# A change to a kernel

A Trainium2 kernel in raw Bass. Each change is traced through the code before it is run; then its result is given, and at the end why.

## The inputs

From the reference program:

~~~python
D_MODEL = 1024
BATCH = 1
SEQ = 256
DEPTH = 2
CHUNK = 64
Q_BLOCK = 128
N_MIXERS = 3
EPS = 1e-6
RET_HEADS = 4
RET_DK = D_MODEL
RET_DV = 2 * D_MODEL
RET_HK = RET_DK // RET_HEADS
RET_HV = RET_DV // RET_HEADS
RET_IN = 2 * RET_DK + 2 * RET_DV
ROPE_BASE = 10000.0
FOX_HEADS = 16
FOX_HD = 64
FOX_W = FOX_HEADS * FOX_HD
FOX_IN = 4 * FOX_W + FOX_HEADS
FOX_FORGET_BIAS = 2.0
GLA_HEADS = 4
GLA_DK = D_MODEL // 2
GLA_DV = D_MODEL
GLA_HK = GLA_DK // GLA_HEADS
GLA_HV = GLA_DV // GLA_HEADS
GLA_RANK = 16
GLA_TAU = 16.0
GLA_IN = 2 * GLA_DK + 2 * GLA_DV + GLA_RANK
MAX_POS_OFFSET = 100000
DEPTH_2 = 1
ATTN_WIDTH = D_MODEL // 2
ATTN_HEADS = 8
ATTN_HEAD_DIM = ATTN_WIDTH // ATTN_HEADS
DILATED_PAIRS = ((128, 1), (512, 4), (2048, 16))
ATTN_BLOCK = 128
ROPE_THETA = 10000.0
HGRN_WIDTH = D_MODEL - ATTN_WIDTH
HGRN_EXPAND = 128
HGRN_HEADS = HGRN_WIDTH // HGRN_EXPAND
HGRN_CHUNK = 16
MIX_WIDTH = ATTN_WIDTH + HGRN_WIDTH
NORM_EPS = 1e-6
_drawn_inputs = setup_inputs
def setup_inputs(seed=0):
    out = dict(first_inputs(seed))
    for name, value in second_inputs(seed + 1).items():
        if name != "x":
            out[name + "_2"] = value
    return out
def setup_inputs(seed=0):
    import zlib
    import numpy as np
    out = dict(_drawn_inputs(seed))
    spreads = {}
    factors = {'norm_g': 4.666,
     'fox_b_f': 3.889,
     'fox_q_gain': 8.0,
     'fox_k_gain': 8.0,
     'final_g': 4.754,
     'norm1_w_2': 4.29,
     'hgrn_norm_w_2': 6.869,
     'norm2_w_2': 4.286,
     'final_norm_w_2': 2.716}
    for name, (base, spread) in spreads.items():
        noise = np.random.default_rng([zlib.crc32(name.encode()), seed]).standard_normal(out[name].shape)
        drawn = base * np.exp(spread * noise) if base else spread * noise
        out[name] = __import__('jax').numpy.asarray(drawn.astype(out[name].dtype))
    for name, factor in factors.items():
        out[name] = (out[name] * factor).astype(out[name].dtype)
    return out
~~~

## The kernel

This version passes the check below. Parts that the changes do not touch are left out, as marked.

~~~python
from contextlib import ExitStack
import concourse.bass as bass
import numpy as np
from concourse import mybir
P = 128
D = 1024
S = 256
EPS = 1e-6
FF = 2816
NEG = -1.0e30
F32 = mybir.dt.float32
F32R = mybir.dt.float32r
# ... lines 13 to 56 left out
class Signals(dict):
    def __init__(self, make):
        self.make = make
    def __missing__(self, name):
        self[name] = s = self.make(name)
        return s
class Once:
    def __init__(self, eng):
        self.eng, self.passed = eng, {}
    def wait_ge(self, sem, n):
        if n > self.passed.get(id(sem), 0):
            self.passed[id(sem)] = n
            self.eng.wait_ge(sem, n)
NR, NH, UW = 8, 3, 1024
FIRST_FOX, AHEAD = 64, (42, 44, 46, 48)
def rows_of(W, c0, w, k0, nk):
    return W[k0 * P:(k0 + nk) * P, c0:c0 + w].rearrange("(k p) n -> p k n", p=P)
def weight_stream(mod_w, W0, ret_w_out, W1, fox_w_out, W2, w_out2, WG, w_down):
    def chunk(W, c0):
        return [("w", [(rows_of(W, c0, 512, k, 2), 0)], 512) for k in range(0, 8, 2)]
    def outer(W, nk, columns=(0, 1)):
        ks = list(range(0, nk, 2))
        front = [("w", [(rows_of(W, 512 * c, 512, k, 2), 0)], 512) for k in ks[:-2] for c in columns]
        return front + [("w", [(rows_of(W, c, 512, k, 2), 0)], 512) for c in (0, 512) for k in ks[-2:]]
    def mod(layer, k, c0):
        return ("mod", [(rows_of(mod_w[layer], c0, D, k, 1), 0)], D, layer, k, c0)
    out = []
    for k in range(0, 8, 2):
        out += [("w", [(rows_of(W0, 2048, 1024, k + i, 1), 0)], 1024) for i in range(2)]
# ... lines 86 to 91 left out
    after = (-1, 0, 1, 2, 3, 6, 9, 13, 16, 18, 20, 23, 25, 27, 30, 32, 34, 35, 36, 38, 39, 40, 41, 42)
    fox = [u for c in range(8) for u in chunk(W1, 512 * c)]
    for n in range(-1, len(main)):
        if n >= 0:
            out.append(main[n])
        out += [fox[j] + (FIRST_FOX + j,) for j in range(4) if AHEAD[j] == n]
# ... lines 98 to 126 left out
def program(nc, x_in, c_in, pos_in, mod_w, mod_b, norm_g, ret_w_in, ret_w_out, fox_w_in, fox_b_f,
            fox_q_gain, fox_k_gain, fox_w_out, final_g, norm1_w, w_in2, lb_logits, hgrn_nw, w_out2,
            norm2_w, w_gate_up, w_down, final_nw, consts, out):
    with ExitStack() as ctx:
        def sb(name, shape, dt=F32):
            return ctx.enter_context(nc.sbuf_tensor(name, shape, dt))
        sig = Signals(lambda name: ctx.enter_context(nc.semaphore(name)))
        raw = sb("raw", [P, NR, UW])
        whi = sb("whi", [P, NH, UW], F32R)
        wlo = sb("wlo", [P, NH, UW], F32R)
        ahi = sb("ahi", [P, 30, S], F32R)
        alo = sb("alo", [P, 30, S], F32R)
        x = sb("x", [P, 2, D])
        acc = sb("acc", [P, 3 * D])
        gate = sb("gate", [P, 2, D])
        head = sb("head", [P, C_DEC])
        idf = head[:, C_ID:C_ID + 128]
        tri = head[:, C_TRI:C_TRI + 128]
        invf = head[:, C_INV:C_INV + 128]
        ones = sb("ones", [P, P])
        idb = sb("idb", [P, P], BF16)
        mdb = sb("mdb", [P, 2, P], BF16)
        rows = sb("rows", [P, P])
        cols = sb("cols", [P, 44])
        mbc = sb("mbc", [P, 16])
        mb1 = sb("mb1", [P, 8])
        cact = sb("cact", [P, 8])
        AB = sb("AB", [P, 2, 16])
        st = sb("st", [P, 80])
        with nc.sbuf_tensor("arena", [P, 13888], F32) as arena:
            pass
        arena_r = sb("arena_r", [P, 13888], F32R)
        rowc = sb("rowc", [8, P])
        n1f = sb("n1f", [P, 8])
        lbs = sb("lbs", [P, 2, 4])
        posi = sb("posi", [P, 2], I32)
        posf = sb("posf", [P, 2])
        gains = sb("gains", [P, 2])
        selb = sb("selb", [P, 16], BF16)
        cparts = sb("cparts", [P, 2, 112], BF16)
        cumT = sb("cumT", [P, S], BF16)
        bf = sb("bf", [P, 16])
        fz = sb("fz", [P, 4, 32])
        spare = sb("spare", [P, 1])
        G = [ctx.enter_context(nc.psum_tensor(f"G{i}", [P, 512], F32)) for i in range(4)]
        T = [ctx.enter_context(nc.psum_tensor(f"T{i}", [P, 512], F32)) for i in range(4)]
        Z = G + T
# ... lines 174 to 178 left out
        g_col = cols[:, 0:16].rearrange("p (a k) -> p a k", a=2)
# ... lines 180 to 188 left out
        def sums_of(k, a):
            return (G[a] if k == 0 else T[a] if k == 1 else T[2 + k % 2])[:, 256 + a:257 + a]
# ... lines 191 to 199 left out
        ST = region(10240, 1536).rearrange("p (h n) -> p h n", h=4)
# ... lines 201 to 238 left out
        in_turn = [u for u in range(len(made_in_order)) if not FIRST_FOX <= u < FIRST_FOX + 4]
# ... lines 240 to 244 left out
        own_tiles = {FIRST_FOX + j: [arena_r[:, at:at + 1024] for at in ats]
# ... lines 246 to 273 left out
        def _(e):
# ... lines 275 to 318 left out
            def keep_warm(n):
                for _ in range(n):
                    e.transpose(G[2][:, 0:P], idf, idf)
# ... lines 322 to 341 left out
            def own_rows(g, i, a):
                r0 = VECTOR_ROWS[g]
                for r in range(r0, 8):
                    e.matmul(sums_of(SUMMED[g][i], a), mod_tile(g)[:, a, r, i * P:(i + 1) * P], cact[:, r:r + 1], start=r == r0, stop=False)
            def other_rows(g, i, a):
                on_.wait_ge(sig["macc"], g + 1)
                return e.matmul(sums_of(SUMMED[g][i], a), macc[:, g % 2, a, i * P:(i + 1) * P], ones[:, 0:1], start=False, stop=True)
# ... lines 349 to 356 left out
            def first_sums(g, between=None):
# ... lines 358 to 364 left out
                d.then_inc(sig["sums"], 1)
                summed(g)
            def shift_scale(g):
                mod_landed(g)
                for i, k in enumerate(SUMMED[g]):
# ... lines 370 to 372 left out
                    d.then_inc(sig["sums"], 1)
                    summed(k)
            def rows_unit(u, k, columns=(0, 1)):
# ... lines 376 to 378 left out
                for c in columns:
                    wh, wl = hi[:, c * 512:(c + 1) * 512], lo[:, c * 512:(c + 1) * 512]
                    for m in range(2):
                        ah, al = ahi[:, k, m * P:(m + 1) * P], alo[:, k, m * P:(m + 1) * P]
                        o = G[2 * c + m][:, :]
# ... lines 384 to 418 left out
            def turn_qk(n):
                on_.wait_ge(sig["rope"], 4 * n + 4)
                t = bank(("qk", n), sig["qk"], n + 1)
                transposes(t, [qr[:, n % 2, i * P:(i + 1) * P] for i in range(4)], "qk_turned")
            def scores(h):
                on_.wait_ge(sig["qk"], 6 + 2 * (h // 2))
                t = bank(("scores", h), sig["ST"], h + 1)
# ... lines 426 to 429 left out
                d.then_inc(sig["scores"], 1)
            u = 12
            for c in range(4):
                b = c % 2
                accs = pair(b)
                for k in range(4):
# ... lines 436 to 439 left out
                    elif c == 3:
                        scores(k - 2)
                for m in range(2):
                    freed(b, m, "rope", 4 * (2 * c + m) + 2)
            def weigh(h):
                on_.wait_ge(sig["vh"], 2 * h + 2)
                on_.wait_ge(sig["ST"], h + 1)
                t = bank(("weigh", h, 0), sig["normed"], 2 * h + 1)
                e.matmul(t[:, :], ST[:, h, 0:128], vh[:, h % 2, 0, :], start=True, stop=True).then_inc(sig["weigh"], 1)
                t = bank(("weigh", h, 1), sig["normed"], 2 * h + 2)
                e.matmul(t[:, :], ST[:, h, 128:256], vh[:, h % 2, 0, :], start=True, stop=False)
                e.matmul(t[:, :], ST[:, h, 256:384], vh[:, h % 2, 1, :], start=False, stop=True).then_inc(sig["weigh"], 1)
# ... lines 452 to 460 left out
            def left_on(h, k):
                left([on[:, h % 2, m, (k + i) * P:(k + i + 1) * P] for i in range(2) for m in range(2)],
                     8 + 4 * h + k, "gated", 2 * h + 2)
            def after_ss(part):
                if part == 0:
# ... lines 466 to 468 left out
                for j in range(4 * part, 4 * part + 4):
                    d = e.matmul(t[:, j:j + 1], acc[:, j * P:(j + 1) * P], ones[:, 0:1], start=True, stop=True)
                if part == 3:
                    d.then_inc(sig["cols1"], 1)
            def gate_rows(layer, item, sums):
                on_.wait_ge(sig["used"], item + 1)
                for n in range(2):
                    t = bank(("gate", layer, n), sig["gate"], 2 * layer + n + 1)
                    e.matmul(t[:, :], ones[:, :], sums[:, 512 * n:512 * n + 512], start=True, stop=True).then_inc(sig["gate_rows"], 1)
            def chunk_of(b, name, h, between):
                nonlocal u
                accs = pair(b)
                for k in range(4):
                    unit(u, accs, 2 * k, k == 0, k == 3)
                    u += 1
                    for f, *a in between[k]:
                        f(*a)
                for m in range(2):
                    freed(b, m, name, 2 * h + m + 1)
            chunk_of(0, "sg", 1, [[(weigh, 0)], [(turn_qk, 6)], [(turn_qk, 7)], [(scores, 2)]])
            chunk_of(1, "vh", 2, [[(scores, 3)], [(weigh, 1)], [(left_on, 0, 0)], [(left_on, 0, 2)]])
            chunk_of(0, "sg", 2, [[(weigh, 2)], [(left_on, 1, 0)], [(left_on, 1, 2)], []])
            chunk_of(1, "vh", 3, [[], [], [(left_on, 2, 0)], [(left_on, 2, 2)]])
            chunk_of(0, "sg", 3, [[(weigh, 3)], [], [], []])
# ... lines 493 to 566 left out
            for c in range(1, 4):
                b = c % 2
                accs = pair(b)
                for k in range(4):
# ... lines 571 to 581 left out
                    elif k in (1, 2):
# ... lines 583 to 585 left out
            def mask_first(t, m, off_mask):
                if m == 0:
                    e.matmul(t[:, :].rearrange("p (h n) -> p h n", h=4), idb[:, :], mdb[:, 1:2, :].to_broadcast([P, 4, P]), start=True, stop=False)
                elif off_mask:
# ... lines 590 to 594 left out
            def logits(name, groups, g, q, k, off_mask, sums=False):
# ... lines 596 to 603 left out
                if sums:
# ... lines 605 to 646 left out
            def attend(part):
                for what, g in steps[part]:
                    fox[what](g)
            accs = pair(0)
            for k in range(4):
# ... lines 652 to 655 left out
                elif k == 3:
# ... lines 657 to 746 left out
            for k in range(4):
# ... lines 748 to 752 left out
                elif k >= 2:
# ... lines 754 to 816 left out
            for n in range(4):
# ... lines 818 to 822 left out
                elif n >= 2:
# ... lines 824 to 874 left out
        def _(e):
# ... lines 876 to 878 left out
            def tt(o, a, b, op, name):
                e.tensor_tensor(o, a, b, op).then_inc(sig[name], 1)
            def ts(o, a, s1, s2, op0, op1, name):
                if op1 is None:
                    e.tensor_scalar(o, a, s1, None, op0).then_inc(sig[name], 1)
                else:
                    e.tensor_scalar(o, a, s1, s2, op0, op1).then_inc(sig[name], 1)
# ... lines 886 to 890 left out
            sums = {}
            def item():
# ... lines 893 to 896 left out
                if it[0] == "f":
                    on_.wait_ge(sig["narrow_hi"], 1)
                    tt(ahi[:, 29, P:2 * P], raw_tile(n), ahi[:, 29, 0:P].bitcast(F32), ALU.subtract, "used")
                    return
                if it[0] == "w":
                    hi, lo = tiles_of(unit_of[n])
                    on_.wait_ge(sig["hi"], made[unit_of[n]])
                    tt(lo, raw_tile(n), hi.bitcast(F32), ALU.subtract, "used")
# ... lines 905 to 908 left out
                if kind not in sums:
                    on_.wait_ge(sig["acc_in"], 48 if kind == (1, True) else 32)
                sums[kind] = n + 1
                on_.wait_ge(sig["used"], n)
                stt(o, raw_tile(n), col(cact, k), o, ALU.mult, ALU.add, "used")
            def ring_to(u):
                while done[0] <= item_of[u]:
                    item()
            def root(o, ss, n, name, at_, act_name, act_n):
                ts(o, ss, 1.0 / n, EPS, ALU.mult, ALU.add, name)
# ... lines 919 to 921 left out
            def mod_sums(g, r0, r1):
                raw0, o = mod_tile(g), macc[:, g % 2, :, 0:P * len(SUMMED[g])]
                on_.wait_ge(sig["cact"], 1)
                on_.wait_ge(sig["sums"], (0, 0, 1, 2, 4)[g])
                for r in range(r0, r1):
                    i, n = mod_in[g][r // 4 if len(SUMMED[g]) > 1 else 0]
                    on_.wait_ge(sig[f"mod_in{i}"], n)
                    on_.wait_ge(sig["mod_sum"], mod_n[0] if r else 0)
                    a = raw0[:, :, r, :]
                    last = r == VECTOR_ROWS[g] - 1
                    mod_n[0] += not last
                    if r == 0:
                        ts(o, a, col(cact, 0), None, ALU.mult, None, "mod_sum")
                    else:
                        stt(o, a, col(cact, r), o, ALU.mult, ALU.add, "macc" if last else "mod_sum")
            def modulated(k):
                on_.wait_ge(sig["sums"], k + 1)
                on_.wait_ge(sig["columns"], 3)
                tt(AB[:, 0, 8 + k:9 + k], sums_of(k, 0), mbc[:, k:k + 1], ALU.add, "mod0")
                ts(AB[:, 0, k:k + 1], sums_of(k, 1), mb1[:, k:k + 1], g_col[:, 0, k:k + 1], ALU.add, ALU.mult, "mod0")
            def x0_low(k):
                on_.wait_ge(sig["h_hi"], k + 1)
                tt(alo[:, k, :], stage0[:, k % 4, :], ahi[:, k, :].bitcast(F32), ALU.subtract, "x0")
            on_.wait_ge(sig["sq"], 2)
            ts(st[:, 0:2], st[:, 0:2], 1.0 / D, EPS, ALU.mult, ALU.add, "rms")
            on_.wait_ge(sig["rms_act"], 1)
            e.reciprocal(st[:, 0:2], st[:, 0:2]).then_inc(sig["rms"], 1)
            mod_sums(0, 0, 4)
            on_.wait_ge(sig["rows_turned"], 1)
            t = T[bank_of["rows"]]
            copy(cols[:, 0:44], t[:, 8:52], "columns")
            copy(mbc[:, :], t[:, 54:70], "columns")
            ts(mb1[:, :], t[:, 62:70], 1.0, None, ALU.add, None, "columns")
            modulated(0)
            ring_to(0)
            x0_low(0)
            copy(gains[:, 1:2], t[:, 53:54], "rows_read")
            ts(gains[:, 0:1], t[:, 52:53], 0.125, None, ALU.mult, None, "rows_read")
            tt(n1f[:, :], t[:, 70:78], n1_col, ALU.mult, "rows_read")
            mod_sums(1, 0, 4)
            ring_to(1)
            modulated(1)
            ring_to(2)
            x0_low(1)
            for g in (2, 3, 4):
                k, u = 2 * g - 2, 3 * g - 3
                mod_sums(g, 0, 4)
                ring_to(u - 1)
                mod_sums(g, 4, 7)
                ring_to(u)
                modulated(k)
                modulated(k + 1)
                x0_low(k)
                ring_to(u + 1)
                x0_low(k + 1)
            ring_to(11)
            tt(lbs[:, 0, :], lb_col[:, 0:4], lb_col[:, 4:8], ALU.subtract, "rows_read")
            def x_split(n, slot, k0, m, stage):
                p = SPLIT_ORDER.index(n)
                ms = slice(m * P, m * P + P)
                for z in range(2):
                    on_.wait_ge(sig["x_act"], 2 * p + z + 1)
                    copy(ahi[:, slot + k0 + 2 * z:slot + k0 + 2 * z + 2, ms], stage[:, (2 * p + z) % 4, :, :], "x_split")
                for z in range(2):
                    b = slot + k0 + 2 * z
                    on_.wait_ge(sig["x_split"], 4 * p + 1 + z)
                    tt(alo[:, b:b + 2, ms], stage[:, (2 * p + z) % 4, :, :], ahi[:, b:b + 2, ms].bitcast(F32), ALU.subtract, "x_split")
            stage1 = acc[:, 2048:3072].rearrange("p (z n s) -> p z n s", z=4, n=2)
            def rope(n, src):
                m = n % 2
                on_.wait_ge(sig["sincos"], 2)
                on_.wait_ge(sig["rope"], 4 * n)
                A = rot[:, 0, :].rearrange("p (b n) -> p b n", n=P)
                B = rot[:, 1, :].rearrange("p (b n) -> p b n", n=P)
                s = src[:, :].rearrange("p (b n) -> p b n", n=P)
                tt(A, s, bc(cs[:, 0, m, None, :], P, 4, P), ALU.mult, "rope")
                tt(B, s, bc(cs[:, 1, m, None, :], P, 4, P), ALU.mult, "rope")
                A4 = rot[:, 0, :].rearrange("p (h t n) -> p h t n", t=2, n=P)
                B4 = rot[:, 1, :].rearrange("p (h t n) -> p h t n", t=2, n=P)
                o = qr[:, n % 2, :].rearrange("p (h t n) -> p h t n", t=2, n=P)
                on_.wait_ge(sig["rope"], 4 * n + 2)
                on_.wait_ge(sig["qk_turned"], n - 1)
                tt(o[:, :, 0, :], A4[:, :, 0, :], B4[:, :, 1, :], ALU.subtract, "rope")
                tt(o[:, :, 1, :], B4[:, :, 0, :], A4[:, :, 1, :], ALU.add, "rope")
            def angles(part):
                BIG, PI = 12582912.0, 3.1415925
                if part == 0:
                    on_.wait_ge(sig["small_in"], 64)
                    copy(posf[:, :], posi[:, :], "posf")
                    on_.wait_ge(sig["small_in"], 64)
                    on_.wait_ge(sig["posf"], 1)
                    for m in range(2):
                        ts(tmp_r[:, m, :], invf, posf[:, m:m + 1], None, ALU.mult, None, "angle")
                    on_.wait_ge(sig["angle"], 2)
                    ts(tmp_k, tmp_r, 1.0 / (2 * np.pi), BIG, ALU.mult, ALU.add, "angle")
                    on_.wait_ge(sig["angle"], 3)
                    ts(tmp_k, tmp_k, BIG, None, ALU.subtract, None, "angle")
                elif part == 1:
                    for i, step in enumerate((6.28125, 1014 * 2.0 ** -19, 2 * np.pi - 6.28125 - 1014 * 2.0 ** -19)):
                        on_.wait_ge(sig["angle"], 4 + i)
                        stt(tmp_r, tmp_k, -step, tmp_r, ALU.mult, ALU.add, "angle")
                else:
                    on_.wait_ge(sig["angle"], 7)
                    ts(tmp_k, tmp_r, np.pi / 2, -2 * np.pi, ALU.is_gt, ALU.mult, "angle")
                    on_.wait_ge(sig["angle"], 8)
                    stt(tmp_k, tmp_r, np.pi / 2, tmp_k, ALU.add, ALU.add, "angle")
                    on_.wait_ge(sig["angle"], 9)
                    ts(tmp_r, tmp_r, PI, -PI, ALU.min, ALU.max, "angle")
                    ts(tmp_k, tmp_k, PI, -PI, ALU.min, ALU.max, "angle")
            def scored(h):
                on_.wait_ge(sig["dec_in"], 16)
                on_.wait_ge(sig["scores"], h + 1)
                tt(ST[:, h, :], T[bank_of["scores", h]][:, 0:384], dec[:, h, :], ALU.mult, "ST")
            u = 12
            ring_to(u)
            for part in range(3):
                angles(part)
            for c in range(4):
                for k in range(4):
                    ring_to(u + 2)
                    u += 1
                    if c == 3 and k >= 2:
                        scored(k - 2)
                on_.wait_ge(sig["g"], done_at[u - 1, 1])
                for m in range(2):
                    rope(2 * c + m, G[2 * (c % 2) + m])
            def weighed(h):
                on_.wait_ge(sig["normed"], 2 * h)
                for m in range(2):
                    t = T[bank_of["weigh", h, m]]
                    s6 = st[:, 8 + 6 * m:14 + 6 * m]
                    mv = st[:, 20 + 2 * m:22 + 2 * m]
                    at_ = 10 * h + 3 * m
                    on_.wait_ge(sig["weigh"], 2 * h + m + 1)
                    e.bn_stats(s6, t[:, :]).then_inc(sig["weigh_dve"], 1)
                    on_.wait_ge(sig["weigh_dve"], at_ + 1)
                    e.bn_aggr(mv, s6).then_inc(sig["weigh_dve"], 1)
                    on_.wait_ge(sig["weigh_dve"], at_ + 2)
                    ts(mv[:, 1:2], mv[:, 1:2], EPS, None, ALU.add, None, "weigh_dve")
                for m in range(2):
# ... lines 1062 to 1067 left out
            def left_low(slot):
# ... lines 1069 to 1071 left out
                tt(alo[:, slot:slot + 2, :], t2, ahi[:, slot:slot + 2, :].bitcast(F32), ALU.subtract, "left_lo")
            def after_ss():
                on_.wait_ge(sig["cols1"], 1)
                t = T[bank_of["ss1"]]
                copy(AB[:, 1, 8:16], t[:, 0:8], "mod1")
                stt(AB[:, 1, 0:8], t[:, 8:16], 1.0, g_col[:, 1, :], ALU.add, ALU.mult, "mod1")
            def gated(h):
                for m in range(2):
                    on_.wait_ge(sig["sg"], 2 * h + m + 1)
                    on_.wait_ge(sig["normed"], 2 * h + m + 1)
                    tt(on[:, h % 2, m, :], on[:, h % 2, m, :], sgr[:, m, :], ALU.mult, "gated")
            def chunk_of(between):
                nonlocal u
                for k in range(4):
                    ring_to(u + 2)
                    u += 1
                    for f, *a in between[k]:
                        f(*a)
            chunk_of([[(weighed, 0)], [], [(gated, 0)], [(scored, 2)]])
            chunk_of([[(scored, 3)], [(weighed, 1)], [(left_low, 8)], [(left_low, 10), (gated, 1)]])
            chunk_of([[(weighed, 2)], [(left_low, 12)], [(left_low, 14)], [(gated, 2)]])
            chunk_of([[], [], [(left_low, 16)], [(left_low, 18)]])
            chunk_of([[(weighed, 3)], [], [], [(gated, 3)]])
            def add_gated(i, c, m, b, layer, res, same):
                cs_ = slice(512 * c, 512 * c + 512)
                y = res[:, m, :]
                on_.wait_ge(sig[f"res{b}"], 2 * same + 2)
                on_.wait_ge(sig["g"], done_at[u_out[c], m])
                on_.wait_ge(sig["gate"], 2 * layer + 2)
                tt(y, G[2 * c + m][:, :], gate[:, layer, cs_], ALU.mult, f"res{b}")
                on_.wait_ge(sig[f"res{b}"], 2 * i + 1)
                tt(x[:, m, cs_], x[:, m, cs_], y, ALU.add, f"res{b}")
            def rms_of(m, b, act_n):
                r = st[:, 72 + m:73 + m]
                tt(r, st[:, 64 + 2 * m:65 + 2 * m], st[:, 65 + 2 * m:66 + 2 * m], ALU.add, f"rms{b}")
# ... lines 1107 to 1124 left out
            ts(xn1[:, 0, :], x[:, 0, :], col(st, 72), None, ALU.mult, None, "xn1")
# ... lines 1126 to 1131 left out
            ts(xn1[:, 1, :], x[:, 1, :], col(st, 73), None, ALU.mult, None, "xn1")
# ... lines 1133 to 1135 left out
            def head_norm(n):
# ... lines 1137 to 1141 left out
                tt(hd[:, m, :].rearrange("p (h n) -> p h n", h=8), G[2 * (c % 2) + m][:, :].rearrange("p (h n) -> p h n", h=8),
                   bc(s8[:, :, None], P, 8, 64), ALU.mult, "hd")
            def cum_parts():
                n, part = fz[:, 3, :], [cparts[:, :, 16 * i:16 * i + 16] for i in range(3)]
# ... lines 1146 to 1148 left out
                ts(n, T[bank_of["cum"]][:, 0:32], -1.0, None, ALU.mult, None, "cum")
                on_.wait_ge(sig["cum"], 1)
                copy(part[0], by_m[3], "cum_parts")
                on_.wait_ge(sig["cum_parts"], 1)
                tt(by_m[0], by_m[3], part[0], ALU.subtract, "cum_parts")
                on_.wait_ge(sig["cum_parts"], 2)
                copy(part[1], by_m[0], "cum_parts")
                on_.wait_ge(sig["cum_parts"], 3)
                tt(by_m[1], by_m[0], part[1], ALU.subtract, "cum_parts")
                on_.wait_ge(sig["cum_parts"], 4)
                copy(part[2], by_m[1], "cum_parts")
                on_.wait_ge(sig["cum_parts"], 5)
                copy(cparts[:, :, 64:112], cparts[:, :, 0:48], "cum_parts")
            def head_rms(c):
                for m in range(2):
                    on_.wait_ge(sig["head_sq"], 2 * c + m + 1)
                    e.tensor_reduce(st[:, 24 + 8 * m:32 + 8 * m], PBf[:, m, :].rearrange("p (h n) -> p h n", h=8), AX.X, ALU.add).then_inc(sig["head_rms"], 1)
# ... lines 1166 to 1168 left out
            for c in range(4):
# ... lines 1170 to 1182 left out
                if c == 0:
# ... lines 1184 to 1186 left out
                    tt(fz[:, 0, :].rearrange("p (m n) -> p m n", m=2), T[bank_of["forget_t"]][:, 0:32].rearrange("p (m n) -> p m n", m=2),
                       bc(bf[:, None, :], P, 2, 16), ALU.add, "forget")
# ... lines 1189 to 1192 left out
            def attention(name, groups, PT, out_heads):
# ... lines 1194 to 1200 left out
                def flip(g):
# ... lines 1202 to 1207 left out
                    elif m == 0:
                        tt(o.rearrange("p (h n) -> p h n", h=4), t[:, :].rearrange("p (h n) -> p h n", h=4),
                           bc(cT[:, None, 0:P], P, 4, P), ALU.mult, f"{name}_turned")
                    else:
                        tt(o.rearrange("p (h n) -> p h n", h=2), t[:, :].rearrange("p (h n) -> p h n", h=2),
                           bc(cT[:, None, P:3 * P], P, 2, 2 * P), ALU.mult, f"{name}_turned")
                def weighted(g):
# ... lines 1215 to 1221 left out
                    tt(out_heads[:, m, heads[0] // 2:heads[-1] // 2 + 1, heads[0] % 2, :], o4[:, :, 0:64], bc(rs[:, 0:n, None], P, n, 64), ALU.mult, f"{name}_out")
# ... lines 1223 to 1225 left out
            def gated_fox(c):
                for m in range(2):
# ... lines 1228 to 1230 left out
                    tt(o, o, sgf[:, m, :] if c == 0 else sgf1[m], ALU.mult, "fox_gated")
            def attend(part):
                for what, g in steps[part]:
# ... lines 1234 to 1252 left out
            for n in range(4):
# ... lines 1254 to 1257 left out
                elif n < 3:
# ... lines 1259 to 1272 left out
            def norm_f():
# ... lines 1274 to 1277 left out
                tt(v, sx[:, :, 0], sx[:, :, 1], ALU.add, "norm_f")
                tt(w, sf[:, :, 0], sf[:, :, 1], ALU.add, "norm_f")
                on_.wait_ge(sig["norm_f"], 1)
                ts(v, v, 1.0 / D, EPS, ALU.mult, ALU.add, "norm_f")
                on_.wait_ge(sig["norm_f"], 2)
                ts(w, w, 1.0 / D, None, ALU.mult, None, "norm_f")
                on_.wait_ge(sig["norm_f"], 4)
                stt(r2, v, EPS, w, ALU.mult, ALU.add, "norm_f")
# ... lines 1286 to 1294 left out
            def to_tok(name, b):
                for m in range(2):
# ... lines 1297 to 1299 left out
                    ts(tok[:, m, :], G[2 * b + m][:, :], col(st, 76 + m), None, ALU.mult, None, f"{name}_tok")
            def hg_start():
                on_.wait_ge(sig["lb"], 2)
                on_.wait_ge(sig["f"], 2)
                for h in range(4):
                    ts(fk[:, h, :], fk[:, h, :], lbs[:, 1, h:h + 1], lbs[:, 0, h:h + 1], ALU.mult, ALU.add, "hg_dve")
                on_.wait_ge(sig["hg_dve"], 4)
                ts(kS[0], fk, -1.0, 1.0, ALU.mult, ALU.add, "hg_dve")
            def level(n):
                if n == 8:
                    return
                for m in range(2):
# ... lines 1312 to 1314 left out
                    if n == 0:
                        on_.wait_ge(sig["mix_in"], 32)
                        tt(SH[:, 2 * m, :, :], t4, bc(lvl[:, None, 0:P], P, 4, P), ALU.mult, "near")
# ... lines 1318 to 1323 left out
            def next_level(n):
                if n == 0:
                    on_.wait_ge(sig["q"], 2)
                    on_.wait_ge(sig["hg_dve"], 5)
                    tt(qP[1], qP[0], fk, ALU.mult, "hg_dve")
# ... lines 1329 to 1340 left out
                tt(q4[qn][:, :, 1, :], q4[qi][:, :, 1, :], bc(pr[:, :, 0:1], P, nb, m), ALU.mult, "hg_dve")
                tt(k4[kn][:, :, 0, :], k4[ki][:, :, 0, :], bc(pr[:, :, 1:2], P, nb, m), ALU.mult, "hg_dve")
                on_.wait_ge(sig["q_turned"], 2)
                tt(TM[n % 2][:, 0:nb][:, :, None], pr[:, :, 0:1], pr[:, :, 1:2], ALU.mult, "hg_dve")
            def rope_win(c, b):
                for m in range(2):
# ... lines 1347 to 1349 left out
                    s = G[2 * b + m][:, :].rearrange("p (b n) -> p b n", n=32)
# ... lines 1351 to 1358 left out
                    tt(o[:, :, 0, :], A4[:, :, 0, :], B4[:, :, 1, :], ALU.subtract, "win_rope")
                    tt(o[:, :, 1, :], B4[:, :, 0, :], A4[:, :, 1, :], ALU.add, "win_rope")
            for k in range(4):
# ... lines 1362 to 1370 left out
                tt(f2[:, m, cs_], x[:, m, cs_], fg[:, cs_], ALU.mult, "f_prod")
            for k in range(4):
# ... lines 1373 to 1376 left out
                elif k == 1:
# ... lines 1378 to 1383 left out
            for k in range(4):
# ... lines 1385 to 1388 left out
                elif k >= 2:
# ... lines 1390 to 1423 left out
            e.tensor_reduce(s8, TM[0].rearrange("p (h n) -> p h n", h=8), AX.X, ALU.add).then_inc(sig["hg_norm"], 1)
# ... lines 1425 to 1427 left out
            for m in range(2):
                t = T[bank_of["hg_values", m]]
                tt(mix[:, m, 512:1024].rearrange("p (h n) -> p h n", h=4), t[:, :].rearrange("p (h n) -> p h n", h=4),
# ... lines 1431 to 1439 left out
            for n in range(4):
# ... lines 1441 to 1444 left out
                elif n == 1:
                    on_.wait_ge(sig["sgb"], 2)
                    for m in range(2):
                        on_.wait_ge(sig["hg_norm"], 4 + m)
                        tt(mix[:, m, 512:1024], mix[:, m, 512:1024], sgb[:, m, :], ALU.mult, "hg_norm")
                else:
                    left_low_scaled(2 * n, 2 * n - 4)
            def add_plain(c, m, b):
# ... lines 1453 to 1455 left out
                tt(x[:, m, cs_], G[2 * c + m][:, :], x[:, m, cs_], ALU.add, f"res{b}")
# ... lines 1457 to 1477 left out
            for c in range(6):
                for k in range(4):
# ... lines 1480 to 1484 left out
                    if c == 0 and k == 2:
# ... lines 1486 to 1488 left out
                        tt(r, sx[:, :, 0], sx[:, :, 1], ALU.add, "rms2")
# ... lines 1490 to 1493 left out
                if c < 5:
# ... lines 1495 to 1498 left out
                    hidden(c, 512, G[2:4], 0)
                else:
                    hidden(c, 256, G[0:2], 256)
# ... lines 1502 to 1524 left out
        def _(e):
            on_ = Once(e)
            def act(o, a, f, name=None, scale=1.0, bias=0.0, accum=None):
                if accum is not None:
                    d = e.activation(o, a, f, scale=scale, bias=bias, accum_out=accum)
                elif f == ACT.Copy:
                    d = e.activation(o, a, f, scale=scale)
                else:
                    d = e.activation(o, a, f, scale=scale, bias=bias)
                if name:
                    d.then_inc(sig[name], 1)
            done = [0]
            def ring_to(u):
                while done[0] <= item_of[u]:
                    n = done[0]
                    done[0] += 1
                    if items[n][0] == "mod":
                        continue
                    on_.wait_ge(sig[f"raw{n % NR}"], landed[n])
                    if items[n][0] == "f":
                        act(ahi[:, 29, 0:P], raw_tile(n), ACT.Copy, "narrow_hi")
                        continue
                    v = unit_of[n]
                    if v in own_tiles:
                        on_.wait_ge(sig["scores"], 4)
                        on_.wait_ge(sig["weigh"], 8)
                        on_.wait_ge(sig["ST"], 4)
                    elif before_it(v) is not None:
                        on_.wait_ge(sig["g"], done_at[before_it(v), 1])
                    act(tiles_of(v)[0], raw_tile(n), ACT.Copy, "hi")
            def x_act(n, stage, k0, f, scale, shift=None, halves=(0, 1)):
                p = SPLIT_ORDER.index(n)
                t = T[bank_of["x", n]]
                on_.wait_ge(sig["x_turned"], n + 1)
                for z in halves:
                    on_.wait_ge(sig["x_split"], 4 * (p - 2) + 3 + z)
                    for i in range(2):
                        k = 2 * z + i
                        act(stage[:, (2 * p + z) % 4, i, :], t[:, k * P:(k + 1) * P], f, "x_act" if i else None,
                            scale=scale(k0 + k), bias=shift(k0 + k) if shift else 0.0)
            def sqrt_table():
                on_.wait_ge(sig["filled"], 2)
# ... lines 1567 to 1572 left out
            e.dma_start(head[:, 0:128], consts[:, 0:128]).then_inc(sig["id_in"], 16)
            e.dma_start(rowc[:, :], c_in.rearrange("a (r n) -> (a r) n", n=P)).then_inc(sig["c_in"], 16)
            on_.wait_ge(sig["c_turned"], 1)
            act(cact[:, :], T[bank_of["c"]][:, 0:8], ACT.Silu, "cact")
            for m in range(2):
                on_.wait_ge(sig[f"x_in{m}"], 16)
                act(xn0[:, m, :], x[:, m, :], ACT.Square, "sq", accum=st[:, m:m + 1])
            on_.wait_ge(sig["rms"], 1)
            act(st[:, 0:2], st[:, 0:2], ACT.Sqrt, "rms_act")
            def normal(k0):
                on_.wait_ge(sig["rms"], 2)
                for m in range(2):
                    act(xn0[:, m, k0 * P:(k0 + 4) * P], x[:, m, k0 * P:(k0 + 4) * P], ACT.Copy, "xn", scale=col(st, m))
            def x0_high(k):
                on_.wait_ge(sig["x0_turned"], k + 1)
                on_.wait_ge(sig["mod0"], 2 * k + 2)
                on_.wait_ge(sig["x0"], k - 3)
                act(stage0[:, k % 4, :], T[2 + k % 2][:, 0:256], ACT.Identity, "h_in", scale=col(AB[:, 0, :], k), bias=col(AB[:, 0, :], 8 + k))
                on_.wait_ge(sig["h_in"], k + 1)
                act(ahi[:, k, :], stage0[:, k % 4, :], ACT.Copy, "h_hi")
            normal(0)
            ring_to(0)
            x0_high(0)
            normal(4)
            ring_to(2)
            x0_high(1)
            for k in (2, 4, 6):
                ring_to(3 * k // 2 + 1)
# ... lines 1601 to 1604 left out
            def mod_scale(layer):
                return lambda k: col(AB[:, layer, :], k)
            def mod_shift(layer):
                return lambda k: col(AB[:, layer, :], 8 + k)
            stage1 = acc[:, 2048:3072].rearrange("p (z n s) -> p z n s", z=4, n=2)
            def values_of(h, c, b):
                on_.wait_ge(sig["g"], c)
                on_.wait_ge(sig["weigh"], 2 * h - 2)
                for m in range(2):
                    act(vh[:, h % 2, m, :], G[2 * b + m][:, :], ACT.Copy, "vh")
            def gates_of(h, banks):
                for m in range(2):
                    on_.wait_ge(sig["gated"], 2 * h + m - 1)
# ... lines 1618 to 1633 left out
            for c in range(4):
                for k in range(4):
# ... lines 1636 to 1639 left out
                    elif c == 0 and k == 2:
                        on_.wait_ge(sig["rows_read"], 4)
                        act(lbs[:, 1, :], lbs[:, 0, :], ACT.Sigmoid, "lb", scale=-1.0)
                        on_.wait_ge(sig["lb"], 1)
                        act(lbs[:, 0, :], lbs[:, 0, :], ACT.Sigmoid, "lb")
                    elif c == 0 and k == 3:
# ... lines 1646 to 1653 left out
            def normalise(h):
                for m in range(2):
                    on_.wait_ge(sig["weigh_dve"], 10 * h + 8 + 2 * m)
                    on_.wait_ge(sig["left_turned"], 2 * h - 2)
                    act(on[:, h % 2, m, :], T[bank_of["weigh", h, m]][:, :], ACT.Identity, "normed",
                        scale=st[:, 21 + 2 * m:22 + 2 * m], bias=st[:, 2 + m:3 + m])
            def chunk_of(between):
                nonlocal u
                for k in range(4):
                    ring_to(u + 2)
                    u += 1
                    for f, *a in between[k]:
                        f(*a)
                on_.wait_ge(sig["g"], done_at[u - 1, 1])
            chunk_of([[(weigh_roots, 0)], [(normalise, 0), (turned_qk, 6)], [(turned_qk, 7)], []])
            gates_of(1, G[0:2])
            chunk_of([[], [(weigh_roots, 1)], [(normalise, 1), (left_high, 8)], [(left_high, 10)]])
            values_of(2, done_at[u - 1, 1], 1)
            chunk_of([[(weigh_roots, 2)], [(normalise, 2), (left_high, 12)], [(left_high, 14)], []])
            gates_of(2, G[0:2])
            chunk_of([[], [], [(left_high, 16)], [(left_high, 18)]])
            values_of(3, done_at[u - 1, 1], 1)
            chunk_of([[(weigh_roots, 3)], [(normalise, 3)], [], []])
            gates_of(3, G[0:2])
# ... lines 1678 to 1704 left out
            x_act(0, stage1, 0, ACT.Identity, mod_scale(1), mod_shift(1))
            square(1, 1, 0, 8)
            x_act(1, stage1, 4, ACT.Identity, mod_scale(1), mod_shift(1), (0,))
            root(1, 0, 5)
            x_act(1, stage1, 4, ACT.Identity, mod_scale(1), mod_shift(1), (1,))
            x_act(2, stage1, 0, ACT.Identity, mod_scale(1), mod_shift(1))
            x_act(3, stage1, 4, ACT.Identity, mod_scale(1), mod_shift(1))
            def heads(n):
# ... lines 1713 to 1715 left out
                act((qF, kF)[c // 2][:, 4 * (c % 2):4 * (c % 2) + 4, m * P:(m + 1) * P],
                    T[bank_of["heads", n]][:, :].rearrange("p (b n) -> p b n", b=4), ACT.Copy, "heads", scale=gains[:, c // 2:c // 2 + 1])
            u += 2
            for c in range(4):
                for k in range(4):
# ... lines 1721 to 1729 left out
                    elif c > 1 and k in (1, 2):
                        heads(2 * c - 3 + k)
                on_.wait_ge(sig["g"], done_at[u - 1, 1])
                for m in range(2):
                    on_.wait_ge(sig["head_rms"], 4 * c + m - 3)
                    act(PBf[:, m, :], G[2 * (c % 2) + m][:, :], ACT.Square, "head_sq")
                on_.wait_ge(sig["head_rms"], 4 * c + 3)
                act(st[:, 24:40], st[:, 24:40], ACT.Sqrt, "head_act")
                if c == 0:
                    ring_to(u + 2)
                    on_.wait_ge(sig["log_f"], 1)
                    act(fz[:, 1, :], fz[:, 1, :], ACT.Exp, "log_act", scale=-1.0)
                    on_.wait_ge(sig["log_act"], 1)
                    act(fz[:, 1, :], fz[:, 1, :], ACT.Ln, "log_act", bias=ones[:, 0:1])
            def weights_of(name, groups, PB, steps):
                for what, g in steps:
# ... lines 1746 to 1752 left out
                    for k in range(n):
                        act(PB[:, r, k * nk:(k + 1) * nk], t[:, k * nk:(k + 1) * nk], ACT.Exp,
                            f"{name}_exp" if k == n - 1 else None, bias=col(st, 44 + 4 * r + k))
            steps = attention_steps(len(FOX))
            for k in range(4):
# ... lines 1758 to 1761 left out
                elif k == 3:
                    gate_copies(1)
                    weights_of("fox", FOX, PBf, steps[0])
            def fox_va(c, b):
                on_.wait_ge(sig["g"], done_at[u - 1, 1])
                on_.wait_ge(sig["v_one"], 1)
                for m in range(2):
                    act(va[:, m, 8 * c:8 * c + 8, 0:64], G[2 * b + m][:, :].rearrange("p (h n) -> p h n", h=8), ACT.Copy, "va")
            def fox_silu(c, b):
# ... lines 1771 to 1773 left out
                for m in range(2):
                    act(sgf[:, m, :] if c == 0 else sgf1[m], G[2 * b + m][:, :], ACT.Silu, "fox_silu")
# ... lines 1776 to 1817 left out
            def from_four(name, n, o, f, scale=1.0):
                on_.wait_ge(sig[f"{name}_turned"], n + 1)
                act(o, T[bank_of[name, n]][:, :].rearrange("p (h n) -> p h n", h=4), f, name, scale=scale)
# ... lines 1821 to 1838 left out
            for k in range(4):
# ... lines 1840 to 1846 left out
                elif k == 3:
                    for m in range(2):
                        from_four("f", m, fk[:, :, m * P:(m + 1) * P], ACT.Sigmoid)
            for k in range(4):
# ... lines 1851 to 1855 left out
                elif k == 3:
# ... lines 1857 to 1875 left out
            for m in range(2):
                act(vaw[:, m, :, 0:64], G[m][:, :].rearrange("p (h n) -> p h n", h=8), ACT.Copy, "vaw", scale=col(st, 76 + m))
# ... lines 1878 to 1886 left out
            for m in range(2):
                act(vb[:, m, :], G[2 + m][:, :], ACT.Copy, "vb", scale=col(st, 76 + m))
# ... lines 1889 to 1896 left out
            for m in range(2):
                act(sgb[:, m, :], G[m][:, :], ACT.Silu, "sgb", scale=col(st, 76 + m))
# ... lines 1899 to 1903 left out
            def left_high_scaled(slot, k):
# ... lines 1905 to 1907 left out
                for n in range(2):
                    act(ahi[:, slot + n, :], t[:, n * S:(n + 1) * S], ACT.Copy, "left_hi" if n else None, scale=col(hn_col, k + n))
            for n in range(4):
# ... lines 1911 to 1914 left out
                elif n >= 2:
# ... lines 1916 to 1925 left out
            for c in range(6):
# ... lines 1927 to 1945 left out
                for m in range(2):
                    act(sgt[:, c % 2, m, 0:w], G[m][:, 0:w], ACT.Silu, "silu", scale=col(st, 72 + m))
# ... lines 1948 to 1970 left out
        def _(e):
# ... lines 1972 to 1993 left out
            e.dma_start(head[:, C_INV:C_INV + P], consts[:, C_INV:C_INV + P]).then_inc(sig["small_in"], 16)
            e.dma_start(head[:, C_TRI:C_TRI + P], consts[:, C_TRI:C_TRI + P]).then_inc(sig["small_in"], 16)
            on_.wait_ge(sig["acc_zero"], 1)
            e.dma_start(acc[0:1, 0:2 * D], mod_b[1:2, 0:2 * D]).then_inc(sig["acc_in"], 16)
            e.dma_start(acc[0:1, 2 * D:3 * D], mod_b[0:1, 2 * D:3 * D]).then_inc(sig["acc_in"], 16)
            on_.wait_ge(sig["used"], 12)
            e.dma_start(head[:, C_MO:C_DEC], consts[:, C_MO:C_DEC]).then_inc(sig["head2_in"], 16)
            on_.wait_ge(sig["head2_in"], 16)
            e.tensor_copy(mdb[:, :, :], head[:, C_MO:C_MO + 256].rearrange("p (a n) -> p a n", a=2)).then_inc(sig["masks"], 1)
            e.tensor_copy(selb[:, :], head[:, C_SEL:C_SEL + 16]).then_inc(sig["masks"], 1)
            on_.wait_ge(sig["rope"], 32)
            fill(gate[:, 1, :], 0.0, "acc_zero")
            on_.wait_ge(sig["acc_zero"], 2)
            e.dma_start(gate[0:1, 1, :], mod_b[1:2, 2 * D:3 * D]).then_inc(sig["acc_in"], 16)
            on_.wait_ge(sig["weigh"], 8)
            on_.wait_ge(sig["left_turned"], 8)
            on_.wait_ge(sig["res0"], 8)
            fill(va[:, :, :, 64:65], 1.0, "v_one")
            on_.wait_ge(sig["fox_logits"], len(FOX))
            e.dma_start(fg, final_g.rearrange("(a n) -> a n", a=1).partition_broadcast(P).rearrange("p a n -> p (a n)")).then_inc(sig["mix_in"], 16)
            e.dma_start(lvl, consts[:, C_LVL:C_LVL + 1024]).then_inc(sig["mix_in"], 16)
            on_.wait_ge(sig["fox_flip"], len(FOX))
            on_.wait_ge(sig["fox_values"], len(FOX))
            fill(vaw[:, :, :, 64:65], 1.0, "v_one")
        @block.sync
        def _(e):
            on_ = Once(e)
            def load_mod(g):
                n, o = P * len(SUMMED[g]), mod_tile(g)
                on_.wait_ge(sig["mod0"], (0, 0, 0, 4, 8)[g])
                for part in range(len(SUMMED[g])):
                    r0, nr = 4 * part, 8 // len(SUMMED[g])
                    for a in range(2):
                        e.dma_start(o[:, a, r0:r0 + nr, :], rows_of(mod_w[0], D * a + P * SUMMED[g][0], n, r0, nr)).then_inc(sig[f"mod_in{mod_in[g][part][0]}"], 16)
# ... lines 2028 to 2063 left out
~~~

## The check

Each version is built for the chip and then run in the instruction-level simulator with its race detector on. The run must end, and the outputs must be finite and agree with the reference within bounds. A version can fail by a data race, a semaphore race, a deadlock, NaN or inf, wrong values, a read of memory that it has not written, or a refusal by the build. The simulator fills memory that was never written with NaN and refuses most reads of bytes that still belong to an earlier tile.

## Change 1, to the kernel above

~~~diff
--- before.py
+++ after.py
@@ -68,7 +68,7 @@
             self.passed[id(sem)] = n
             self.eng.wait_ge(sem, n)
 NR, NH, UW = 8, 3, 1024
-FIRST_FOX, AHEAD = 64, (42, 44, 46, 48)
+FIRST_FOX, AHEAD = 64, (19, 20, 46, 48)
 def rows_of(W, c0, w, k0, nk):
     return W[k0 * P:(k0 + nk) * P, c0:c0 + w].rearrange("(k p) n -> p k n", p=P)
 def weight_stream(mod_w, W0, ret_w_out, W1, fox_w_out, W2, w_out2, WG, w_down):
@@ -1546,9 +1546,7 @@
                         continue
                     v = unit_of[n]
                     if v in own_tiles:
-                        on_.wait_ge(sig["scores"], 4)
-                        on_.wait_ge(sig["weigh"], 8)
-                        on_.wait_ge(sig["ST"], 4)
+                        pass
                     elif before_it(v) is not None:
                         on_.wait_ge(sig["g"], done_at[before_it(v), 1])
                     act(tiles_of(v)[0], raw_tile(n), ACT.Copy, "hi")
@@ -2005,7 +2003,6 @@
             fill(gate[:, 1, :], 0.0, "acc_zero")
             on_.wait_ge(sig["acc_zero"], 2)
             e.dma_start(gate[0:1, 1, :], mod_b[1:2, 2 * D:3 * D]).then_inc(sig["acc_in"], 16)
-            on_.wait_ge(sig["weigh"], 8)
             on_.wait_ge(sig["left_turned"], 8)
             on_.wait_ge(sig["res0"], 8)
             fill(va[:, :, :, 64:65], 1.0, "v_one")
~~~

### Trace

1. Hunks in order.
 - `AHEAD` goes from `(42, 44, 46, 48)` to `(19, 20, 46, 48)`: stream positions of fox units 64 and 65, hence their raw slots, `landed`, `made` and `used` counts.
 - ACT `ring_to`: for `v in own_tiles` the waits `scores` 4, `weigh` 8, `ST` 4 become `pass`. The write behind them is `act(tiles_of(v)[0], raw_tile(n), ACT.Copy, "hi")` into `arena_r`.
 - Gpsimd: `on_.wait_ge(sig["weigh"], 8)` leaves, ahead of the `va` fill.

2. Gpsimd hunk. Does the fill of `va` lose an order? `left_turned` 8 remains. The `left_on` calls wait `gated` up to `2*h+2`; for h = 3 DVE's `gated(3)` waits `normed` 8. `normalise(3)` on ACT waits `weigh_dve` 38 and 40, which DVE reaches only after `weigh` 8. The last `left_turned` lines are left out, but two signals per head would make 8 the end of head 3. The wait looks redundant, so this hunk brings no fault that can be shown.

3. Stream positions. PE sets `u = 12` before its loop of four chunks (12..27), then five `chunk_of` calls take 28..47. With `FIRST_FOX` 64, 16 units 48..63 remain for the retention output. Lines 86 to 91 are left out, but main[n] as unit 12+n fits: 52 entries, 12..63. Then old position 42 is after unit 54, and new 19 and 20 are after units 31 and 32. The order becomes 31, 64, 32, 65, 33.

4. Units 66 and 67 without the waits. They follow units 58 and 60. By then ACT has issued `normalise(3)`, whose wait implies `weigh` 8; `weigh(3)` waits `ST` 4, and `scored(3)` waits `scores` 4. For these two the removed waits were covered already.

5. When does ACT meet 64 and 65? First ACT `chunk_of` (sg, head 1): k=0, u=28, `ring_to(30)`; k=1, `ring_to(31)`; k=2, `ring_to(32)`, which passes item 64 on the way; k=3, `ring_to(33)`, which passes 65. Before that ACT has done only `weigh_roots(0)`, `normalise(0)`, `turned_qk(6)`, then `turned_qk(7)` after k=2. Nothing there awaits `scores` 3 or 4, `ST` 3 or 4, or `weigh` 3 to 8.

6. What runs on the other engines then? PE: `(scores, 2)` after unit 31, `(scores, 3)` after unit 32, `weigh(1)`, `weigh(2)`, `weigh(3)` after units 33, 36, 44. DVE: `scored(2)` after its `ring_to(33)`, then `scored(3)`. `vh` for heads 2 and 3 is written by ACT in `values_of` later still. So turned q and k, `dec`, `ST` and `vh` are all live when 64 and 65 are made.

7. Do the own tiles share those bytes? `own_tiles` takes two 1024-word pieces of `arena_r` per unit, 8192 words of 13888. `ST = region(10240, 1536)` is defined beside them. The `ats` list is left out, so exact overlap cannot be read. By printed shapes `ST` takes 1536 words, `dec` 1536, `vh` 2048, and q with k about 4096 if unduplicated; `on` takes 2048 more. The remainder cannot hold 8192 words, though units 64 and 65 alone (4096) are not pinned. The removed waits name exactly the last readers: `scores` 4 for q and k, `ST` 4 for `dec`, `weigh` 8 for `ST` and `vh`.

8. Does another wait close it? `on_.wait_ge(sig[f"raw{n % NR}"], landed[n])` orders only the load. Besides `raw`, the DVE low part waits only `hi`. The engines are independent processors; as the Trainium skill's architecture page states, unsynced access to the same memory is a hazard. The `hi` copy against PE's `scores(3)` reads or DVE's `ST` write has no order.

9. Deadlock check: the early items now wait for nothing late, and DVE and ACT consume the stream in one order. `before_it` runs over `in_turn`, which excludes 64 to 67. No cycle is visible; keeping the old waits here would have made one, since `weigh` 8 needs `vh` from ACT itself.

10. Weighing. The early write of units 64 and 65 into live arena space is the likely fault, and an unordered cross-engine access is met before any output comparison. Wrong values are second, if the overlap were only with ACT's own later writes. A pass needs both tiles in space already dead at unit 32, which the unseen `ats` could allow. A data race is forecast.

Verdict before the run: it fails with a data race (chance of passing: 17 in 100).

### Result

The version read memory that it had not written, or went out of bounds.

~~~text
RuntimeError: Attempt to read data for sbuf tensor arena (id: 25) accessed memory that's potentially conflicting with
  - arena_r (line 132, 
~~~

## Why change 1 failed

Another version passed the same check. Against the failing version (the hunks that bear on the fault; 8 others are left out):

~~~diff
--- before.py
+++ after.py
@@ -68,7 +68,7 @@
             self.passed[id(sem)] = n
             self.eng.wait_ge(sem, n)
 NR, NH, UW = 8, 3, 1024
-FIRST_FOX, AHEAD = 64, (19, 20, 46, 48)
+FIRST_FOX, AHEAD = 64, (42, 44, 46, 48)
 def rows_of(W, c0, w, k0, nk):
     return W[k0 * P:(k0 + nk) * P, c0:c0 + w].rearrange("(k p) n -> p k n", p=P)
 def weight_stream(mod_w, W0, ret_w_out, W1, fox_w_out, W2, w_out2, WG, w_down):
@@ -1546,7 +1539,9 @@
                         continue
                     v = unit_of[n]
                     if v in own_tiles:
-                        pass
+                        on_.wait_ge(sig["scores"], 4)
+                        on_.wait_ge(sig["weigh"], 8)
+                        on_.wait_ge(sig["ST"], 4)
                     elif before_it(v) is not None:
                         on_.wait_ge(sig["g"], done_at[before_it(v), 1])
                     act(tiles_of(v)[0], raw_tile(n), ACT.Copy, "hi")
~~~

`AHEAD = (19, 20, 46, 48)` puts fox units 64 and 65 right after units 31 and 32, and `pass` removes the waits on `scores`, `weigh` and `ST`. ACT's `ring_to(32)` and `ring_to(33)` then write their tiles while retention data is still needed.

The deciding rule comes from the stated check and the message: the simulator refuses most reads of bytes belonging to another tensor. The code allocates `arena`, closes its scope with `pass`, then allocates `arena_r` of the same byte size, and `own_tiles` are slices of `arena_r`. The message has a read through `arena` finding bytes held by `arena_r`.

The message names no instruction. A likely reader is PE reading q or k. DVE's `ring_to(32)` and `ring_to(33)` wait on `hi` for units 64 and 65 in turn and write their low parts before `scored(2)`.

Restoring `(42, 44, 46, 48)` and the three waits cures it: the tiles are written after the last readers. The Pool wait on `weigh` that change 1 also drops looks redundant beside `left_turned`.

A chip has no owner check, so by the code the reader would take weight values as retention data: harm, not run.

The trace in hindsight. Steps 5 to 7 found the early write. Step 8 went wrong: it said the `hi` copy against "PE's `scores(3)` reads or DVE's `ST` write has no order". For DVE the printed code gives one: `on_.wait_ge(sig["hi"], made[unit_of[n]])` runs for 64 inside `ring_to(32)` and for 65 inside `ring_to(33)`, and `(scored, 2)` follows on the same queue. `weigh(2)` inherits that order through its wait on `ST` 3. For unit 64 the claim fails for PE as well: `scores(3)` waits `qk` 8, which by the bank count `n + 1` needs ACT's `turned_qk(7)`, issued after `ring_to(32)`. Where overwritten data is read in such a definite order, it is a refused read rather than a race.

No step visited `with nc.sbuf_tensor("arena", ...) as arena: pass` and the `arena_r` line after it, which with the stated check point to a refused read. Step 10 consequently ranked a race first.

Step 6 rests its claim that `vh` is live on heads 2 and 3, which are written later; what is live then is `vh` of head 1, which `weigh(1)` reads after unit 33. The positions, the `ring_to` counts and the 38 and 40 of `weigh_dve` recount correctly. Step 9's remark that keeping the old waits would deadlock holds. No second fault was named.

To carry over. When a prefetch into memory shared by two tensor names is moved earlier, check whether the old data's readers wait on the prefetch itself. If they do, for every write of it, the overwrite is ordered and most such reads show as a refused read, not a race.
